# A change to a kernel

A Trainium2 kernel in raw Bass. Each change is traced through the code before it is run; then its result is given, and at the end why.

## The inputs

From the reference program:

~~~python
D_MODEL = 1024
BATCH = 1
SEQ = 512
DEPTH = 1
MIX_WIDTH = D_MODEL
HEAD_DIM = 64
ATT_WIDTH = MIX_WIDTH // 2
ATT_HEADS = ATT_WIDTH // HEAD_DIM
IDX_HEADS = 4
IDX_DIM = HEAD_DIM
TOPK_MAX = 256
Q_BLOCK = 128
ROPE_THETA = 10000.0
INDEXER_SCALE = (IDX_HEADS ** -0.5) * (IDX_DIM ** -0.5)
SSD_WIDTH = MIX_WIDTH - ATT_WIDTH
SSD_HEAD_DIM = 64
SSD_HEADS = SSD_WIDTH // SSD_HEAD_DIM
SSD_GROUPS = 2
D_STATE = 64
CONV_WIDTH = 4
CONV_CH = SSD_WIDTH + 2 * SSD_GROUPS * D_STATE
CHUNK = 128
N_GROUPS_MOE = 4
EXPERTS_PER_GROUP = 4
N_EXPERTS = N_GROUPS_MOE * EXPERTS_PER_GROUP
TOP_K_IN_GROUP = 2
EXPERT_FF = 256
ALPHA = (2 * DEPTH) ** 0.25
BETA = (8 * DEPTH) ** -0.25
LN_EPS = 1e-5
IN_SPLIT_SIZES = (ATT_WIDTH, HEAD_DIM, HEAD_DIM, IDX_HEADS * IDX_DIM, IDX_DIM, IDX_HEADS, SSD_WIDTH, CONV_CH, SSD_HEADS)
IN_WIDTH = sum(IN_SPLIT_SIZES)
IN_SPLIT_POINTS = tuple(int(v) for v in np.cumsum(IN_SPLIT_SIZES)[:-1])
BLOCK = 128
EPS = 1e-6
MLA_HEADS = 8
MLA_NOPE = 64
def setup_inputs(seed=0):
    out = dict(first_inputs(seed))
    for name, value in second_inputs(seed + 1).items():
        if name != "x":
            out[name + "_2"] = value
    return out
def setup_inputs(seed=0):
    import zlib
    import numpy as np
    out = dict(_drawn_inputs(seed))
    spreads = {}
    factors = {'conv_b': 2.947,
     'b_route_group': 4.511,
     'b_route_expert': 4.594,
     'norm_attn_2': 4.921,
     'b_gate_2': 14.94,
     'norm_ckv_2': 3.734,
     'q_norm_mla_2': 5.187,
     'k_norm_mla_2': 4.442,
     'q_norm_dil_2': 4.383,
     'k_norm_dil_2': 5.154,
     'b_router_group_2': 19.601,
     'b_router_expert_2': 30.57,
     'norm_ffn_2': 6.447}
    for name, (base, spread) in spreads.items():
        noise = np.random.default_rng([zlib.crc32(name.encode()), seed]).standard_normal(out[name].shape)
        drawn = base * np.exp(spread * noise) if base else spread * noise
        out[name] = jnp.asarray(drawn.astype(out[name].dtype))
    for name, factor in factors.items():
        out[name] = (out[name] * factor).astype(out[name].dtype)
    return out
~~~

## The kernel

This version passes the check below. Parts that the changes do not touch are left out, as marked.

~~~python
from contextlib import ExitStack, nullcontext
import numpy as np
import concourse.bass as bass
from concourse import mybir
F32 = mybir.dt.float32
BF16 = mybir.dt.bfloat16
F32R = mybir.dt.float32r
I32 = mybir.dt.int32
U32 = mybir.dt.uint32
ALU = mybir.AluOpType
ACT = mybir.ActivationFunctionType
AX = mybir.AxisListType.X
P = 128
SEQ = 512
TT = SEQ // P
DM = 1024
KD = DM // P
# ... lines 18 to 31 left out
FF = 256
E1, G1 = 16, 4
E2, G2 = 32, 4
S1, S2 = 96, 64
W_SLOTS = 4
SLOTS_2 = 7
def most_tiles(experts, slots):
    return experts + 2 * SEQ // slots
SLOTS1, SLOTS2 = S1 * most_tiles(E1, S1), S2 * most_tiles(E2, S2)
VECS = [("dt_bias", 8), ("a_log", 8), ("d_skip", 8), ("ssd_norm_w", 512), ("ln1_g", DM), ("ln1_b", DM),
        ("b1", G1 + E1), ("ln2_g", DM), ("ln2_b", DM), ("norm_attn", DM), ("norm_ckv", 256),
        ("q_norm_mla", 96), ("k_norm_mla", 96), ("q_norm_dil", 192), ("k_norm_dil", 192),
        ("b_gate", 2 * DM), ("norm_ffn", DM), ("b2", G2 + E2)]
# ... lines 45 to 112 left out
class Core:
    def __init__(self, nc, ctx, d):
        self.nc, self.ctx, self.d = nc, ctx, d
        self.uid = 0
        self.held = ExitStack()
# ... lines 118 to 120 left out
        self.chunks_loaded = 0
        self.gather_sems = [ctx.enter_context(nc.semaphore(f"gathered{i}")) for i in range(4 + 2 * TT)]
    def sem(self, name):
        self.uid += 1
        sem = self.held.enter_context(self.nc.semaphore(f"{name}_{self.uid}"))
        self.held_sems.append(sem)
        return sem
    def lasting_sem(self, name):
        return self.ctx.enter_context(self.nc.semaphore(name))
    def retire(self):
        old = self.held, self.held_sems
        self.held, self.held_sems = ExitStack(), []
        return old
    def sb(self, ctx, name, shape, dt=F32, side="left"):
        return ctx.enter_context(self.nc.sbuf_tensor(name, shape, dt, side=side))
    def ps(self, ctx, name, shape=(P, 512), dt=F32):
        return ctx.enter_context(self.nc.psum_tensor(name, list(shape), dt))
    def turned_rows(self, ctx, name):
        self.rows_held = ctx.enter_context(ExitStack())
# ... lines 140 to 143 left out
    def next_pieces(self, eng, split):
        n = self.chunks_loaded - 2
# ... lines 146 to 148 left out
    def load_chunk(self, sp, chunk):
        slot = self.chunks_loaded % 2
        kd, width = chunk.shape[1:]
        sp.dma_start(self.w[:, slot, 0:kd, 0:width], chunk).then_inc(self.w_in[slot], 16)
        self.chunks_loaded += 1
# ... lines 154 to 161 left out
    def vec(self, name):
        a, w = VEC_AT[name]
        return self.d["vecs"][:, a:a + w]
# ... lines 165 to 172 left out
def transpose_split(k, name, src, dst, blocks):
    nc = k.nc
    with ExitStack() as s:
# ... lines 176 to 200 left out
def transpose_tiles(k, name, src, dst, blocks):
    nc = k.nc
    with ExitStack() as s:
# ... lines 204 to 234 left out
def place_block1(k, ctx):
    with ExitStack() as over:
        k.sb(over, "consts_kept", [P, CONST_AT["upto"][0]])
        k.w1_over_consts = k.sb(over, "e2_w1_6a", [P, 5 * 2 * FF])
    k.consts = k.sb(k.ctx, "consts", [P, NCONST])
    k.consts_b = k.sb(k.ctx, "consts_b", [P, NCONST_B], BF16)
    k.x1 = k.sb(k.ctx, "x_res", [P, TT, DM])
    k.row_stats = k.sb(k.ctx, "row_stats", [P, TT, 2, 6])
    k.logits = k.sb(k.ctx, "logits", [P, TT, G2 + E2])
    with ExitStack() as over:
        k.w1_over_rows = [k.sb(over, f"e2_w1_{i}", [P, KD * 2 * FF]) for i in (2, 3)]
# ... lines 246 to 255 left out
def front(k, ctx):
# ... lines 257 to 271 left out
        for tt in tiles:
            ins = dve.max(best[:, tt], scores[tt][:])
        step(ins)
        for tt in tiles:
# ... lines 276 to 279 left out
    with ExitStack() as s:
# ... lines 281 to 311 left out
        with nc.Block() as block:
            @block.sync
            def _(sp):
# ... lines 315 to 320 left out
                sp.dma_start(k.ssd_vec[:, 24:536], k.vec("ssd_norm_w")).then_inc(vec_in, 16)
# ... lines 322 to 640 left out
def attention(k, name, units, out, lanes=2, stats=None, sync=None, aside=None, retired=None, shared=False, fill=0):
# ... lines 642 to 658 left out
    with ExitStack() as s:
# ... lines 660 to 688 left out
        with nc.Block() as block:
# ... lines 690 to 694 left out
            def _(pool):
# ... lines 696 to 698 left out
                if retired is not None:
                    for sem in retired[1]:
# ... lines 701 to 818 left out
    if retired is not None:
        retired[0].close()
def state_space(k, ctx):
# ... lines 822 to 826 left out
    with ExitStack() as s2:
# ... lines 828 to 958 left out
                    pool.tensor_tensor(At[:, u % 2], bc(k.c("after"), 1, 4), bc(A[:, c, 4 * g:4 * g + 4], 2, P),
                                       ALU.mult).then_inc(at_ready, 1)
# ... lines 961 to 1130 left out
def out_rows(k, name, src, xT, tmp, vecs, loads, router, lg, rows, finished, scale=None, gain_cols=None, early=None, over_rows=None):
    nc, x1 = k.nc, k.x1
    centred = gain_cols is None
    W = lg.shape[-1]
    q0, READY = k.chunks_loaded - 2, 4
    gain, shift = vecs
    with ExitStack() as s:
# ... lines 1138 to 1155 left out
        with nc.Block() as block:
            @block.sync
            def _(sp):
# ... lines 1159 to 1165 left out
                if early:
                    early(sp)
                for tt in range(TT):
# ... lines 1169 to 1172 left out
                    sp.dma_start(rows[tt * P:(tt + 1) * P, :], finished(tt)).then_inc(k.rows_stored, 16)
# ... lines 1174 to 1288 left out
            def _(dve):
# ... lines 1290 to 1307 left out
                def logits_of(tt):
                    dve.wait_ge(logits, max(TT - 1, tt + 1))
                    bank = logits_bank(tt)
                    if centred:
                        step(dve.tensor_tensor(lg[:, tt, :], bank, bv[:], ALU.add))
                    else:
                        step(dve.scalar_tensor_tensor(lg[:, tt, :], bank, m[:, 3, tt:tt + 1], bv[:], ALU.mult, ALU.add))
# ... lines 1315 to 1328 left out
                for tt in range(TT):
# ... lines 1330 to 1339 left out
                    else:
# ... lines 1341 to 1343 left out
                        dve.tensor_scalar(m[:, 1, tt:tt + 1], m[:, 0, tt:tt + 1], 1.0 / DM, EPS, ALU.mult,
# ... lines 1345 to 1371 left out
        for tt in range(TT):
# ... lines 1373 to 1377 left out
def project(k, name, lhsT, chunks, evac, ahead=0, then=(), after=None, turn=None, aside=None, aside_act=None, load=None, ready=0, prefill=False):
# ... lines 1379 to 1383 left out
    q0 = k.chunks_loaded - ahead
# ... lines 1385 to 1387 left out
    with ExitStack() as s:
# ... lines 1389 to 1481 left out
                            if b >= 2:
                                pe.wait_ge(turn_out, b - 1)
                            for tt in range(TT):
                                a = turn_src(b // 4, tt, b % 4)
                                ins = pe.transpose(tbanks[b % 2][0:a.shape[1], tt * P:(tt + 1) * P], a, k.c("ident"))
                            ins.then_inc(turned, 1)
            @block.vector
            def _(dve):
                step = Chain(dve, step_d)
                if aside:
                    aside(dve, step)
                for i in range(n):
                    for tt in range(TT):
                        if tt < TT - 1:
                            dve.wait_ge(done, i * (TT - 1) + tt + 1)
                        else:
                            dve.wait_ge(piece_done, kd * (i + 1))
                        evac(dve, step, i, tt, banks[(i * TT + tt) % NBANK]).then_inc(free, 1)
                        dve.wait_ge(free, i * TT + tt + 1)
                    if i < afters:
                        if first:
                            first(dve, step, i).then_inc(first_done, 1)
                        else:
                            dve.sem_inc(first_done, 1)
                        if last:
                            dve.wait_ge(middle_done, i + 1)
                            last(dve, step, i)
                            dve.sem_inc(finished, 1)
def expert_weights(k, name, ctx):
    w1 = [k.sb(ctx, f"{name}_w1_{i}", [P, KD * 2 * FF]) for i in range(W_SLOTS)]
    w2 = [k.sb(ctx, f"{name}_w2_{i}", [P, 2 * DM]) for i in range(W_SLOTS)]
    w1_in, w2_in = ([k.sem(f"{name}_{n}{i}") for i in range(W_SLOTS)] for n in ("w1", "w2"))
    return w1, w2, w1_in, w2_in
def first_loads(sp, weights, slots, w_gu, w_dn):
    w1, w2, w1_in, w2_in = weights
    for e in slots:
        sp.dma_start(w1[e][:], w_gu[e]).then_inc(w1_in[e], 16)
        sp.dma_start(w2[e][:], w_dn[e]).then_inc(w2_in[e], 16)
def route(k, name, E, G, S, lg, ctx, loads, retired, rows, x_in):
    nc = k.nc
    PG, NT, W = E // G, most_tiles(E, S), G + E
    J = -(-SEQ // S) - 1
    k.gate = k.sb(ctx, f"{name}_gate", [P, 2, TT])
    k.slot = k.sb(ctx, f"{name}_slot", [P, 2, TT], U32)
    GROUPS = 2 if 2 * S == P else 1
    k.tok_of = k.sb(ctx, f"{name}_tok_of", [GROUPS * S, NT], U32)
    parts = rows.rearrange("t (m f) -> (t m) f", m=GROUPS)
    k.xg = [k.sb(ctx, f"{name}_xg{i}", [GROUPS * S, DM // GROUPS]) for i in range(2)]
    k.y_of = k.sb(ctx, f"{name}_y_of", [P, NT], U32) if 2 * S == P else None
    k.exp_of = k.sb(ctx, f"{name}_exp_of", [1, NT - E], I32)
    k.used = k.sb(ctx, f"{name}_used", [1, 1], I32)
    with ExitStack() as s:
        (group_max, group_sum, group_p, first_max, second_max, gap, gap_exp, pair_sum, share, key_max) = (
            k.sb(s, f"{name}_{n}", [P, TT]) for n in ("gmax", "gsum", "gp", "max1", "max2", "gap", "gapexp", "psum",
                                                      "share", "keymax"))
        g_diff, g_exp, g_key, g_hot = (k.sb(s, f"{name}_g{i}", [P, TT, G]) for i in range(4))
        mine, key, hot1, rest, hot2 = (k.sb(s, f"{name}_e{i}", [P, TT, PG]) for i in range(5))
        wide = k.sb(s, f"{name}_wide", [P, TT, G, PG])
        OH = k.sb(s, f"{name}_oh", [P, 2, TT, G, PG])
        picked = k.sb(s, f"{name}_picked", [P, 2, TT, E])
        M, ones, before = (k.sb(s, f"{name}_{n}", shape, BF16) for n, shape in (("m", [P, TT, E]), ("ones", [P, P]),
                                                                              ("before", [P, P])))
        full = k.sb(s, f"{name}_full", [P, J])
        above = k.sb(s, f"{name}_above", [P, E, J])
        past = k.sb(s, f"{name}_past", [P, 2, TT, J])
        extra, cum, base, zero = (k.sb(s, f"{name}_{n}", [P, E]) for n in ("extra", "cum", "base", "zero"))
        cmp = k.sb(s, f"{name}_cmp", [1, NT - E, E])
        tef = k.sb(s, f"{name}_tef", [1, NT - E])
        pos, q, over, tile, own, r, slotf = (k.sb(s, f"{name}_{n}", [P, 2, TT]) for n in ("pos", "q", "over", "tile",
                                                                                         "own", "r", "slotf"))
        ohr = k.sb(s, f"{name}_ohr", [P, 2, TT, S])
        ohj = k.sb(s, f"{name}_ohj", [P, 2, TT, NT])
        empty = k.sb(s, f"{name}_empty", [P, NT])
        rbank, totals, tbank = (k.ps(s, f"{name}_{n}") for n in ("rbank", "totals", "tbank"))
        (step_d, diff_ready, exp_ready, m_ready, rank_done, oh_ready, tok_done, bits_ready, xg_ready, tok_ready) = (
            k.sem(f"{name}_{n}") for n in ("step", "diff", "exp", "mready", "rank", "oh", "tok", "bits", "xg", "tokready"))
# ... lines 1558 to 1564 stand in the diff
                for sem in retired[1]:
                    pool.sem_clear(sem)
                for x in k.xg:
                    pool.memset(x[:], 0.0).then_inc(xg_ready, 1)
                pool.wait_ge(k.rows_stored, 16 * TT)
                pool.wait_ge(xg_ready, 2)
                pool.wait_ge(tok_ready, 1)
                for b in range(2):
                    pool.indirect_dma_start(k.xg[b][:], None, parts, bass.IndirectOffsetOnAxis(
                        ap=k.tok_of[:, b:b + 1], axis=0), bounds_check=GROUPS * SEQ - 1, oob_is_err=False).then_inc(x_in[b], 16)
            @block.tensor
            def _(pe):
                pe.wait_ge(bits_ready, 3)
                pe.wait_ge(m_ready, 1)
                flat = M[:].rearrange("p t e -> p (t e)")
                for tt in range(TT):
                    pe.matmul(totals[:, 0:E], ones[:], M[:, tt, :], start=(tt == 0), stop=(tt == TT - 1))
                pe.matmul(rbank[:, 0:TT * E], before[:], flat, start=True, stop=False)
                for tt in range(1, TT):
                    ins = pe.matmul(rbank[:, tt * E:TT * E], ones[:], flat[:, 0:(TT - tt) * E], start=False, stop=(tt == TT - 1))
                ins.then_inc(rank_done, 1)
                for j in range(2 * TT):
                    i, tt = divmod(j, TT)
                    if tt == 0:
                        pe.wait_ge(oh_ready, i + 1)
                    for g in range(1 if k.y_of is None else 2):
                        ins = pe.matmul(tbank[g * S:(g + 1) * S, 0:NT], ohr[:, i, tt, :], ohj[:, i, tt, :], start=(j == 0),
                                        stop=(j == 2 * TT - 1))
                ins.then_inc(tok_done, 1)
            @block.scalar
            def _(act):
                act.activation(ones[:], k.c("ones"), ACT.Copy).then_inc(bits_ready, 1)
                act.activation(before[:], k.c("before"), ACT.Copy).then_inc(bits_ready, 1)
                act.activation(full[:], k.c("iota")[:, 1:J + 1], ACT.Copy, scale=float(S)).then_inc(bits_ready, 1)
                act.wait_ge(diff_ready, 1)
                act.activation(g_exp[:], g_diff[:], ACT.Exp).then_inc(exp_ready, 1)
                act.wait_ge(diff_ready, 2)
                act.activation(gap_exp[:], gap[:], ACT.Exp).then_inc(exp_ready, 1)
            @block.vector
            def _(dve):
                step = Chain(dve, step_d)
                def first_best(x, best, down, key, onehot, n):
                    step(dve.reduce_max(best[:], x, AX))
                    step(dve.tensor_tensor(key, x, bc(best[:], 2, n), ALU.is_equal))
                    step(dve.tensor_tensor(key, key, down, ALU.mult))
                    step(dve.reduce_max(key_max[:], key, AX))
                    step(dve.tensor_tensor(onehot, key, bc(key_max[:], 2, n), ALU.is_equal))
                def down(n):
                    return bc(k.c("down")[:, P - n:P], 1, TT)
                def choose(i, hot):
                    step(dve.tensor_tensor(OH[:, i], bc(g_hot[:], 3, PG), bc(hot[:], 2, G), ALU.mult))
                step(dve.memset(zero[:], 0.0))
                gl = lg[:, :, 0:G]
                first_best(gl, group_max, down(G), g_key[:], g_hot[:], G)
                dve.tensor_tensor(g_diff[:], gl, bc(group_max[:], 2, G), ALU.subtract).then_inc(diff_ready, 1)
                step(dve.tensor_tensor(wide[:], lg[:, :, G:W].rearrange("p t (g e) -> p t g e", g=G),
                                       bc(g_hot[:], 3, PG), ALU.mult))
                step(dve.reduce_sum(mine[:], wide[:].rearrange("p t g e -> p t e g"), AX))
                first_best(mine[:], first_max, down(PG), key[:], hot1[:], PG)
                step(dve.scalar_tensor_tensor(rest[:], hot1[:], NEG, mine[:], ALU.mult, ALU.add))
                first_best(rest[:], second_max, down(PG), key[:], hot2[:], PG)
                choose(0, hot1)
                choose(1, hot2)
                flat = OH[:].rearrange("p i t g e -> p i t (g e)")
                dve.tensor_tensor(M[:], flat[:, 0], flat[:, 1], ALU.add).then_inc(m_ready, 1)
                dve.tensor_tensor(gap[:], second_max[:], first_max[:], ALU.subtract).then_inc(diff_ready, 1)
                both, pairs = OH[:].rearrange("p i t g e -> p (i t) (g e)"), picked[:].rearrange("p i t e -> p (i t) e")
                step(dve.tensor_tensor(pairs, both, bc(k.c("iota")[:, 0:E], 1, 2 * TT), ALU.mult))
                step(dve.reduce_sum(own[:], picked[:], AX))
                dve.wait_ge(bits_ready, 3)
                dve.wait_ge(rank_done, 1)
                step(dve.tensor_tensor(above[:], bc(totals[:, 0:E], 2, J), bc(full[:], 1, E), ALU.is_gt))
                step(dve.reduce_sum(extra[:], above[:], AX))
                step(dve.tensor_tensor_scan(cum[:], extra[:], zero[:], 0.0, ALU.add, ALU.add))
                step(dve.scalar_tensor_tensor(base[:], cum[:], E - 1.0, extra[:], ALU.add, ALU.subtract))
# ... lines 1640 to 1646 left out
                step(dve.tensor_scalar(over[:], q[:], 1.0, None, ALU.min))
                step(dve.tensor_tensor(tile[:], tile[:], own[:], ALU.subtract))
                step(dve.tensor_tensor(tile[:], tile[:], over[:], ALU.mult))
# ... lines 1650 to 1682 left out
    retired[0].close()
# ... lines 1684 to 1688 left out
def experts(k, name, E, S, x_in, rows, w_gu, w_dn, out_rows, weights, late, tail):
    nc = k.nc
    NT, R = most_tiles(E, S), W_SLOTS
    w1, w2, w1_in, w2_in = weights
    with ExitStack() as s:
# ... lines 1694 to 1699 left out
        y = [k.sb(s, f"{name}_y{i}", [S, DM]) for i in range(2)]
# ... lines 1701 to 1735 left out
        with nc.Block() as block:
            @block.sync
            def _(sp):
                used = sp.value_load(k.used[0:1, 0:1], min_val=E, max_val=NT)
                def load(e, i, b):
                    t = R * i + b
                    sp.wait_ge(gu_done, t - (R - 1))
                    sp.dma_start(w1[b][:], w_gu[bass.ds(e, 1)].rearrange("a p n -> (a p) n")).then_inc(w1_in[b], 16)
                    sp.wait_ge(w2_lo, t - (R - 1))
                    sp.dma_start(w2[b][:], w_dn[bass.ds(e, 1)].rearrange("a p n -> (a p) n")).then_inc(w2_in[b], 16)
# ... lines 1746 to 1750 left out
                first_loads(sp, weights, late, w_gu, w_dn)
# ... lines 1752 to 1759 left out
            def _(pool):
                used = pool.value_load(k.used[0:1, 0:1], min_val=E, max_val=NT)
                def tile(i, b, more):
                    t = R * i + b
                    if not isinstance(t, int) or t >= 2:
# ... lines 1765 to 1768 left out
                        pool.indirect_dma_start(xg[b % 2][:], None, rows, bass.IndirectOffsetOnAxis(
# ... lines 1770 to 1776 left out
            def _(pe):
# ... lines 1778 to 1787 left out
                def half(t, b, bank, n, signal):
                    for m in range(FF // P):
                        for c in range(KD):
                            for g in range(2):
                                w = c * 2 * FF + (n + m) * P + g * HD
                                ins = pe.matmul(bank[b % 2][g * HD:(g + 1) * HD, m * S:(m + 1) * S], w1[b][:, w:w + HD],
# ... lines 1794 to 1806 left out
                def tile(i, b, more):
                    t = R * i + b
                    pe.wait_ge(w1_in[b], 16 * i + 16)
# ... lines 1810 to 1818 left out
                    half(t, b, ubank, FF // P, gu_done)
# ... lines 1820 to 1826 left out
            def _(dve):
# ... lines 1828 to 1840 left out
                def tile(i, b, more):
# ... lines 1842 to 1846 left out
                    dve.tensor_tensor(w2_part(k.xl, b, 0), w2[b][:].rearrange("p (q n) -> p q n", q=4),
# ... lines 1848 to 1865 left out
            def _(act):
# ... lines 1867 to 1872 left out
                def take_y(i, b):
# ... lines 1874 to 1880 left out
                    act.dma_start(out_rows[bass.ds(t * S, S), :], y[b % 2][:]).then_inc(y_out[b % 2], 16)
                def tile(i, b, more):
# ... lines 1883 to 1889 left out
                    act.wait_ge(w2_in[b], 16 * i + 16)
                    if not isinstance(t, int) or t >= 2:
                        act.wait_ge(y_done, t - 1)
                    act.activation(w2_part(k.xh, b, 0), w2[b][:].rearrange("p (q n) -> p q n", q=4),
# ... lines 1894 to 1908 left out
def experts_moving(k, name, E, S, x_in, rows, w_gu, w_dn, out_rows, weights, late, tail):
    nc = k.nc
    w1, w2, w1_in, w2_in = weights
    NT, R = most_tiles(E, S), len(w1)
    slot = Slots(E, NT, R, 4)
    GROUPS, SLOTS = P // S, out_rows.shape[0]
    U = GROUPS * S
    FG = FF // GROUPS
    YG = DM // GROUPS
    with ExitStack() as s:
# ... lines 1919 to 1941 left out
        def parts_of(b):
            if not isinstance(w1[b], list):
                return [(w1[b], 0)]
            return [(part, sum(x.shape[1] for x in w1[b][:i])) for i, part in enumerate(w1[b])]
# ... lines 1946 to 1949 left out
        parts = rows.rearrange("t (m f) -> (t m) f", m=GROUPS)
# ... lines 1951 to 1953 left out
        halves = out_rows.rearrange("s (m f) -> (s m) f", m=GROUPS)
        with nc.Block() as block:
            @block.sync
            def _(sp):
                used = sp.value_load(k.used[0:1, 0:1], min_val=E, max_val=NT)
                def load(e, t):
                    b, u = slot.of[t], slot.last[t]
                    sp.wait_ge(gu_done, u + 1)
                    for part, a in parts_of(b):
                        n = part.shape[1]
                        sp.dma_start(part[:], w_gu[bass.ds(e, 1), :, a:a + n].rearrange("a p n -> (a p) n")).then_inc(w1_in[b], 16)
                    sp.wait_ge(y_done, u + 1)
                    sp.dma_start(w2[b][:], w_dn[bass.ds(e, 1)].rearrange("a p n -> (a p) n")).then_inc(w2_in[b], 16)
# ... lines 1967 to 2006 left out
            def _(pe):
# ... lines 2008 to 2033 left out
                def down(t):
                    b = slot.of[t]
                    pe.wait_ge(w2_in[b], 16 * slot.turn[t] + 16)
# ... lines 2037 to 2039 left out
                    for m in range(2):
                        for c in range(2):
                            ins = pe.matmul(ybank[t % 2][m * S:(m + 1) * S, :], hT[:, c * S:(c + 1) * S],
                                            w2[b][:, c * DM + m * 512:c * DM + (m + 1) * 512], start=(c == 0), stop=(c == 1))
                    ins.then_inc(y_done, 1)
                def tile(t, more):
                    b = slot.of[t]
                    pe.wait_ge(w1_in[b], 16 * len(parts_of(b)) * (slot.turn[t] + 1))
# ... lines 2048 to 2116 left out
class Combine:
    def __init__(self, k, name, out_rows, room, x, out):
        self.k, self.out_rows, self.x, self.out = k, out_rows, x, out
        self.rows = [room[j // 4][:, j % 4 * DM:(j % 4 + 1) * DM] for j in range(2 * TT)]
# ... lines 2121 to 2125 left out
    def gather(self, pool):
        pool.wait_ge(self.stored, 1)
        for j in range(2 * TT):
            tt, i = divmod(j, 2)
            pool.indirect_dma_start(self.rows[j], None, self.out_rows, bass.IndirectOffsetOnAxis(
                ap=self.k.slot[:, i, tt:tt + 1], axis=0)).then_inc(self.row_in[j], 16)
    def add(self, dve):
        x = self.x
        for tt in range(TT):
            for i in range(2):
                j = 2 * tt + i
                dve.wait_ge(self.row_in[j], self.row_base[j] + 16)
                dve.scalar_tensor_tensor(x[:, tt, :], self.rows[j], self.k.gate[:, i, tt:tt + 1], x[:, tt, :],
# ... lines 2139 to 2141 left out
        for tt in range(TT):
# ... lines 2143 to 2145 left out
class CombineAndNorm:
    def __init__(self, k, name, out_rows, room, scale, vecs, then):
        self.k, self.out_rows, self.scale, self.then = k, out_rows, scale, then
        self.rows = [room[j // 4][:, j % 4 * DM:(j % 4 + 1) * DM] for j in range(2 * TT)]
# ... lines 2150 to 2158 left out
    def load(self, sp):
        for i, n in enumerate(("ln2_g", "ln2_b")):
            sp.dma_start(self.vecs[:, i, :], self.k.vec(n)).then_inc(self.vec_in, 16)
# ... lines 2162 to 2168 left out
    def gather(self, pool):
        pool.wait_ge(self.stored, 1)
        for j in range(2 * TT):
            tt, i = divmod(j, 2)
            pool.indirect_dma_start(self.rows[j], None, self.out_rows, bass.IndirectOffsetOnAxis(
                ap=self.k.slot[:, i, tt:tt + 1], axis=0)).then_inc(self.row_in[j], 16)
    def scale_rows(self, act):
        for tt in range(TT):
            act.activation(self.k.x1[:, tt, :], self.k.x1[:, tt, :], ACT.Copy, scale=self.scale).then_inc(self.scaled, 1)
    def turn(self, pe, banks, idle):
        for tt in range(TT):
# ... lines 2180 to 2184 left out
            for b in range(KD):
                ins = pe.transpose(banks[tt % 2][b // 4][:, b % 4 * P:(b % 4 + 1) * P],
                                   self.rows[2 * tt + 1][:, b * P:(b + 1) * P], self.k.c("ident"))
# ... lines 2188 to 2192 left out
    def roots(self, act, banks):
# ... lines 2194 to 2197 left out
        def square(tt):
            act.wait_ge(self.x_done, tt + 1)
            act.activation(self.rows[2 * tt], self.k.x1[:, tt, :], ACT.Square, accum_out=m[:, 3, tt:tt + 1]).then_inc(
                self.squared, 1)
        def scaled_row(tt):
# ... lines 2203 to 2205 left out
            act.activation(self.rows[2 * tt + 1], self.k.x1[:, tt, :], ACT.Copy, scale=m[:, 6, tt:tt + 1]).then_inc(
# ... lines 2207 to 2216 left out
        for tt in range(1, TT):
# ... lines 2218 to 2223 left out
    def add(self, dve, banks):
        k, m = self.k, self.m
        step, x = Chain(dve, self.step_d), k.x1
        def mean_square(tt):
            dve.wait_ge(self.squared, tt + 1)
            dve.tensor_scalar(m[:, 4, tt:tt + 1], m[:, 3, tt:tt + 1], 1.0 / DM, EPS, ALU.mult, ALU.add).then_inc(
# ... lines 2230 to 2240 left out
        for tt in range(TT):
            dve.wait_ge(self.scaled, tt + 1)
            for i in range(2):
                j = 2 * tt + i
                dve.wait_ge(self.row_in[j], self.row_base[j] + 16)
                dve.scalar_tensor_tensor(x[:, tt, :], self.rows[j], k.gate[:, i, tt:tt + 1], x[:, tt, :],
# ... lines 2247 to 2254 left out
            step(dve.scalar_tensor_tensor(self.rows[2 * tt], x[:, tt, :], self.mv[:, tt, 0:1], self.vecs[:, 0, :],
# ... lines 2256 to 2260 left out
            dve.scalar_tensor_tensor(x[:, tt, :], self.rows[2 * tt], m[:, 2, tt:tt + 1], self.vecs[:, 1, :],
# ... lines 2262 to 2279 left out
def angles(k, dve, step, pi32, pos, work, cos, sin):
# ... lines 2281 to 2284 left out
    ang, turns, over = work
# ... lines 2286 to 2292 left out
    step(dve.tensor_scalar(over[:], cos[:], float(np.pi), -2 * float(np.pi), ALU.is_gt, ALU.mult))
    step(dve.tensor_tensor(cos[:], cos[:], over[:], ALU.add))
    step(dve.tensor_scalar(cos[:], cos[:], EDGE, -EDGE, ALU.min, ALU.max))
    return dve.tensor_scalar(sin[:], sin[:], EDGE, -EDGE, ALU.min, ALU.max)
def latent_projections(k, v, qT, kT):
# ... lines 2298 to 2303 left out
    first_chunk = k.chunks_loaded - 2
    wh, wl = k.w_ring
    with ExitStack() as s:
# ... lines 2307 to 2343 left out
        with nc.Block() as block:
            @block.sync
            def _(sp):
                sp.dma_start(pi32[:], d["positions"]).then_inc(vec_in, 16)
                sp.dma_start(ckv_gain[:], k.vec("norm_ckv")).then_inc(vec_in, 16)
# ... lines 2349 to 2422 left out
            def _(pool):
# ... lines 2424 to 2434 left out
                C, S = bc(cos[:, 3], 1, 4), bc(sin[:, 3], 1, 4)
# ... lines 2436 to 2619 left out
def latent_attention(k):
    nc, d = k.nc, k.d
    with ExitStack() as s:
# ... lines 2623 to 2627 left out
        for tt in order:
# ... lines 2629 to 2633 left out
        retired = k.retire()
        attention(k, "mlaatt", units, lambda g: k.o_mla[:, order[g], :].rearrange("p (h d) -> p h d", h=8), lanes=1,
                  retired=retired, fill=4)
DIL_ORDER = (1, 2, 0)
FOLD = 4
# ... lines 2639 to 2642 left out
def dilated_attention(k, ctx):
    nc, d = k.nc, k.d
    NG, NU = len(DIL), TT * 8
    with ExitStack() as s:
# ... lines 2647 to 2661 left out
        for turn, g in enumerate(DIL_ORDER):
            fold = DIL[g][1] > 1
            with ExitStack() as s1:
# ... lines 2665 to 2673 left out
                project(k, f"dil{g}", lhs, dil_chunks(d, turn), lambda *a: take(*a, turn, nat), ahead=2,
                        load=None if turn else load_gains, ready=4, then=dil_chunks(d, turn + 1)[0:2], after=head_rms(k, s1, f"dilnorm{g}", 2, head),
                        turn=(2, lambda i, tt, b: nat[:, i, tt, b * P:(b + 1) * P], lambda i, b: qkT[:, 4 * i + b, :]))
                units = []
                for tt in range(TT):
                    lo = tt if fold else max(0, tt - 1)
                    for h in range(8):
                        r = slice(HD * (h % 2), HD * (h % 2) + HD)
                        if fold:
                            masks = [(slope4[:, h, :], dfold[:, g - 1, :], 0, P)]
                        else:
                            masks = [(slope[:, h, :], dlo[:, 2 * P - (tt + 1 - lo) * P:], 0, (tt + 1 - lo) * P)]
                        units.append(dict(q=qkT[r, h // 2, tt * P:(tt + 1) * P],
                                          keys=qkT[r, 4 + h // 2, lo * P:(tt + 1) * P], masks=masks,
                                          values=[nat[:, 2, b, h * HD:(h + 1) * HD] for b in range(lo, tt + 1)]))
                def store(sp, out_free, g=g):
                    rows = d["folded"][g - 1].rearrange("(l j) n -> l j n", j=FOLD)
                    for j in range(TT):
                        sp.wait_ge(out_free, j + 1)
                        sp.dma_start(rows[:, j, :], o_raw[:, g, j, :]).then_inc(folded_out, 16)
                def load_back(sp, out_free):
                    sp.wait_ge(folded_out, 2 * TT * 16)
                    for f in (1, 2):
                        sp.dma_start(o_raw[:, f], d["folded"][f - 1].rearrange("(t p) n -> p t n", p=P)).then_inc(
                            folded_in, 16)
                retired = None if turn == 1 else k.retire()
                attention(k, f"dilatt{g}", units, lambda t: o_raw[:, g, t, 0:512].rearrange("p (h d) -> p h d", h=8),
                          stats=[lambda j, count=1, a=a: o_raw[:, g, j // 8, a + j % 8:a + j % 8 + 2 * count - 1:2]
                                 for a in (512, 520)],
                          sync=store if fold else load_back, retired=retired, fill=4)
def merged_branches(k, ctx):
    nc = k.nc
    NG = len(DIL)
    o_raw = k.o_raw
    nmax, den = (o_raw[:, :, :, a:a + 8] for a in (512, 520))
    diff, e, part = (k.sb(ctx, f"merge_{n}", [P, NG, TT, 8]) for n in ("diff", "e", "part"))
    least, total, inv = (k.sb(ctx, f"merge_{n}", [P, TT, 8]) for n in ("least", "total", "inv"))
    tmp = k.sb(ctx, "merge_tmp", [P, 512])
    diff_ready, e_ready = k.sem("merge_diff"), k.sem("merge_e")
    def weights(act):
        act.wait_ge(diff_ready, 1)
        act.activation(e[:], diff[:], ACT.Exp).then_inc(e_ready, 1)
    def merge(dve, step):
        dve.wait_ge(k.folded_in, 2 * 16)
        step(dve.tensor_tensor(least[:], nmax[:, 0], nmax[:, 1], ALU.min))
        step(dve.tensor_tensor(least[:], least[:], nmax[:, 2], ALU.min))
        for g in range(NG):
            ins = dve.tensor_tensor(diff[:, g], least[:], nmax[:, g], ALU.subtract)
            if g < NG - 1:
                step(ins)
        ins.then_inc(diff_ready, 1)
        dve.wait_ge(e_ready, 1)
        for g in range(NG):
            step(dve.tensor_tensor(part[:, g], e[:, g], den[:, g], ALU.mult))
        step(dve.reduce_sum(total[:], part[:].rearrange("p g t h -> p t h g"), AX))
        step(dve.reciprocal(inv[:], total[:]))
        for g in range(NG):
            step(dve.tensor_tensor(e[:, g], e[:, g], inv[:], ALU.mult))
        for tt in range(TT):
            o = k.o_dil[:, tt, :].rearrange("p (h d) -> p h d", h=8)
            t3 = tmp[:].rearrange("p (h d) -> p h d", h=8)
            for g in range(NG):
                w = bc(e[:, g, tt, :], 2, HD)
                x = o_raw[:, g, tt, 0:512].rearrange("p (h d) -> p h d", h=8)
                step(dve.tensor_tensor(t3 if g else o, x, w, ALU.mult))
                if g:
                    step(dve.tensor_tensor(o, o, t3, ALU.add))
    return merge, weights
def second_block(k):
    nc, d = k.nc, k.d
    stage, last = ExitStack(), k.ctx.enter_context(ExitStack())
    k.sb(stage, "block2_w_room", [P, 2, KD, 512])
    k.sb(stage, "block2_ring_room", [P, 2, 4, 512])
    with ExitStack() as s:
        branches, folds = ExitStack(), ExitStack()
# ... lines 2749 to 2754 stand in the diff
            bg_in = k.sem("gate_bias_in")
            def load_bias(sp):
                sp.dma_start(bg[:], k.vec("b_gate")).then_inc(bg_in, 16)
            def half(i):
                return gates[:, i // 2, :, i % 2 * 512:(i % 2 + 1) * 512]
            def add_bias(dve, step, i, tt, bank):
                if (i, tt) == (0, 0):
                    dve.wait_ge(bg_in, 16)
                return dve.tensor_tensor(half(i)[:, tt], bank[:], bg[:, i * 512:(i + 1) * 512], ALU.add)
            def sigmoid(act, i):
                return act.activation(half(i), half(i), ACT.Sigmoid)
            merge, weights = merged_branches(k, s1)
            project(k, "gates", k.xs_lhs, columns(d["w_gates"], 512), add_bias, ahead=2,
                    then=columns(d["w_o_mla"], 512), after=(4, None, sigmoid, None), aside=merge, aside_act=weights, load=load_bias,
                    ready=4, prefill=True)
        folds.close()
        turned = ExitStack()
        oT = [k.sb(turned, f"oT_{x}", [P, 8, SEQ], F32R) for x in ("hi", "lo")]
        transpose_split(k, "oT", lambda tt, b: (k.o_mla if b < 4 else k.o_dil)[:, tt, (b % 4) * P:(b % 4 + 1) * P],
                        lambda b: tuple(x[:, b, :] for x in oT), 8)
        follow = [columns(d["w_o_dil"], 512), columns(d["w_out2"], 512)]
        def gated(dve, step, j, tt, bank, i):
            x, y = (gates[:, n, tt, j * 512:(j + 1) * 512] for n in (i, 0))
# ... lines 2778 to 2784 stand in the diff
                    lambda dve, step, j, tt, bank: gated(dve, step, j, tt, bank, i), ahead=2, then=follow[i],
                    ready=4, prefill=True)
        turned.close()
        branches.close()
        lg = k.logits
        early = [[k.sb(last, f"e2_{n}_{i}", [P, size], side="right") for i in range(2)]
                 for n, size in (("w1", KD * 2 * FF), ("w2", 2 * DM))]
        gain_cols = k.sb(s, "ffn_gain_t", [P, KD])
        k.rows_stored = k.lasting_sem("r2_rows_stored")
        w1_in, w2_in = ([k.lasting_sem(f"e2_{n}{i}") for i in range(SLOTS_2)] for n in ("w1", "w2"))
        spare = k.w[:, 1 - (k.chunks_loaded - 2) % 2].rearrange("p c n -> p (c n)")
        gain = spare[:, 0:DM]
# ... lines 2797 to 2808 stand in the diff
    stage.close()
    k.rows_held.close()
# ... lines 2811 to 2828 stand in the diff
        w1.append([k.w1_over_consts, k.sb(s, "e2_w1_6b", [P, 3 * 2 * FF])])
        experts_moving(k, "e2", E2, S2, k.gather_sems[2:4], d["rows"], d["gu2"], d["dn2"], slots, weights, late,
                       Combine(k, "c2", slots, w1[2:4], k.x1, d["out"]))
def first_block(k):
    nc, d = k.nc, k.d
    with ExitStack() as s:
        place_block1(k, s)
        k.weight_buffers(s, "block1")
        front(k, s)
        state_space(k, s)
        att = k.sb(s, "att1", [P, TT, 512])
        units, retired = [], k.retire()
        bias_step, bias_ready = k.sem("bias_step"), k.sem("bias_ready")
        order = (2, 1, 0, 3)
        for tt in order:
            w = (tt + 1) * P
            for h in range(H1):
                r = slice(HD * (h % 2), HD * (h % 2) + HD)
                units.append(dict(q=k.ropeT[r, h // 2, tt * P:w], keys=k.ropeT[r, 4, 0:w],
                                  masks=[(k.cb("ident_b"), k.key_bias[:, tt, 0:w], 0, w)],
                                  values=[k.v[:, b, 0:HD] for b in range(tt + 1)]))
        units[(TT - 1) * H1]["wait"] = (bias_ready, 1)
        def best_of_last(dve, st):
            n = st - (st + 1) // 4
            if st % 4 == 3 or n >= k.best_rounds:
                return
            k.best_round(dve, Chain(dve, bias_step, 2 * n))
            if n == k.best_rounds - 1:
                k.last_biases(dve).then_inc(bias_ready, 1)
        blank_out, x_nat_in = k.sem("blank_out"), k.sem("x_nat_in")
        def load_beside(sp, out_free):
            for chunk in columns(d["w_out"], 512):
                k.load_chunk(sp, chunk)
            sp.dma_start(k.x1[:], d["x_nat"]).then_inc(x_nat_in, 16)
            sp.wait_ge(x_nat_in, 16)
            first = min(E1 * S1, E2 * S2)
            spare = d["slots"][first:, :].rearrange("(n p) (a f) -> n p a f", p=P, f=256)
            for i in range(spare.shape[0]):
                sp.dma_start(spare[i], bc(k.blank[:], 1, DM // 256)).then_inc(blank_out, 16)
            sp.wait_ge(blank_out, 16 * spare.shape[0])
        attention(k, "dsa", units, lambda g: att[:, order[g], :].rearrange("p (h d) -> p h d", h=8),
                  sync=load_beside, aside=best_of_last, retired=retired, shared=True)
        cat = lambda tt, b: att[:, tt, b * P:(b + 1) * P] if b < 4 else k.y[:, tt, (b - 4) * P:(b - 3) * P]
        lg = k.logits[:, :, 0:G1 + E1]
        k.rows_stored = k.lasting_sem("r1_rows_stored")
        free = k.xbcT[:].rearrange("p c n -> p (c n)")
        gain, shift = free[:, 0:DM], free[:, DM:2 * DM]
        out_rows(k, "out1", cat, k.w[:, (k.chunks_loaded - 2) % 2], k.sz[:].rearrange("p (a t) n -> p a (t n)", a=2),
                 (gain, shift), [(gain, k.vec("ln1_g")), (shift, k.vec("ln1_b"))], (d["w_route1"], k.vec("b1")), lg,
                 d["rows"], lambda tt: k.x1[:, tt, :], scale=ALPHA)
    s, retired = ExitStack(), k.retire()
    with ExitStack() as early:
        k.weight_buffers(early, "block2")
# ... lines 2882 to 2888 stand in the diff
                                                  mla_chunks(d)[0:2]))
def program(nc, d):
    with ExitStack() as ctx:
        k = Core(nc, ctx, d)
        first_block(k)
        second_block(k)
def lay_out(a):
    f = np.float32
    A = {n: np.asarray(v) for n, v in a.items()}
    L = {n: (v[0] if v.ndim > 1 else v) for n, v in A.items() if n not in ("x", "positions_2")}
    o = {}
    x = A["x"][0]
    o["x_nat"] = x.reshape(TT, P, DM).transpose(1, 0, 2)
    o["xT"] = x.T.reshape(KD, P, SEQ).transpose(1, 0, 2)
    w = L["w_in"]
    rows = lambda m: m.reshape(-1, P, m.shape[1]).transpose(1, 0, 2)
    q, kk, vv, iq, ik, iw, z, xbc, dt = np.split(w, np.cumsum([512, 64, 64, 256, 64, 4, 512, 768]), axis=1)
    spare = np.zeros((DM, P - FEW), f)
    cols = np.concatenate([q, kk, kk, iq, ik, ik, xbc, vv, iw, dt, spare], axis=1)
    o["w_in_t"] = cols.reshape(KD, P, -1, P).transpose(2, 1, 0, 3).reshape(-1, P, KD * P)
    o["w_z"] = rows(z)
    cw = np.concatenate([L["conv_w"], L["conv_b"][None]], 0)
    o["convw"] = cw.reshape(5, 6, P).transpose(2, 1, 0)
    o["w_out"] = rows(L["w_out"])
    o["w_route1"] = rows(np.concatenate([L["w_route_group"], L["w_route_expert"]], 1))
    def expert(wg, wu, wd, groups=1):
        E = wg.shape[0]
        parts = [m.reshape(E, DM, groups, 1, FF // groups) for m in (wg, wu)]
        gu = np.concatenate(parts, 3).reshape(E, KD, P, 2 * FF).transpose(0, 2, 1, 3).reshape(E, P, -1)
        return gu, wd.reshape(E, 2, P, DM).transpose(0, 2, 1, 3).reshape(E, P, -1)
    o["gu1"], o["dn1"] = expert(L["w_gate"], L["w_up"], L["w_down"])
    o["gu2"], o["dn2"] = expert(L["w_gate_2"], L["w_up_2"], L["w_down_2"], P // S2)
    v = {"b1": np.concatenate([L["b_route_group"], L["b_route_expert"]]),
         "b2": np.concatenate([L["b_router_group_2"], L["b_router_expert_2"]])}
    for n, width in VECS:
        if n not in v:
            v[n] = L[n] if n in L else L[n + "_2"]
    flat = np.concatenate([np.asarray(v[n]).reshape(-1) for n, _ in VECS])
    o["vecs"] = np.broadcast_to(flat[None], (P, NVEC))
    w2 = L["w_in_2"]
    o["w_mla"] = rows(w2[:, 0:MLA_COLS])
    o["w_dil"] = rows(w2[:, MLA_COLS:MLA_COLS + 9 * 512])
    o["w_gates"] = rows(w2[:, MLA_COLS + 9 * 512:])
    o["w_ukv"] = rows(L["w_ukv_2"])
    o["w_o_mla"], o["w_o_dil"], o["w_out2"] = rows(L["w_o_mla_2"]), rows(L["w_o_dil_2"]), rows(L["w_out_2"])
    o["w_route2"] = rows(np.concatenate([L["w_router_group_2"], L["w_router_expert_2"]], 1))
    o["attn_gain_t"] = L["norm_attn_2"].reshape(KD, P).T
    o["ffn_gain_t"] = L["norm_ffn_2"].reshape(KD, P).T
    o["positions"] = A["positions_2"][0].reshape(TT, P).T.astype(np.int32)
    o["consts"], o["consts_b"] = constants()
    return {n: np.ascontiguousarray(m) for n, m in o.items()}
def kernel(**inputs):
    import concourse.bacc as bacc
    from concourse.bass_utils import run_bass_kernel_spmd
    nc = bacc.Bacc("TRN2", target_bir_lowering=False, num_devices=1)
    arrays = {f"in_{n}": m for n, m in lay_out(inputs).items()}
    d = {n[3:]: nc.dram_tensor(n, m.shape, mybir.dt.from_np(m.dtype), kind="ExternalInput").ap()
         for n, m in arrays.items()}
    d["consts_b"] = d["consts_b"].bitcast(BF16)
    d["rows"] = nc.dram_tensor("token_rows", (SEQ, DM), F32, kind="Internal").ap()
    d["slots"] = nc.dram_tensor("slot_rows", (max(SLOTS1, SLOTS2), DM), F32, kind="Internal").ap()
    d["folded"] = nc.dram_tensor("folded_rows", (2, SEQ, 528), F32, kind="Internal").ap()
    d["out"] = nc.dram_tensor("out", (SEQ, DM), F32, kind="ExternalOutput").ap()
    program(nc, d)
    r = run_bass_kernel_spmd(nc, [arrays], core_ids=[0])
    return r.results[0]["out"].reshape(1, SEQ, DM)
~~~

## The check

Each version is built for the chip and then run in the instruction-level simulator with its race detector on. The run must end, and the outputs must be finite and agree with the reference within bounds. A version can fail by a data race, a semaphore race, a deadlock, NaN or inf, wrong values, a read of memory that it has not written, or a refusal by the build. The simulator fills memory that was never written with NaN and refuses most reads of bytes that still belong to an earlier tile.

## Change 1, to the kernel above

~~~diff
--- before.py
+++ after.py
@@ -1558,7 +1558,6 @@
         with nc.Block() as block:
             @block.sync
             def _(sp):
-                sp.wait_ge(k.rows_stored, 16 * TT)
                 loads(sp)
             @block.gpsimd
             def _(pool):
@@ -2749,6 +2748,8 @@
         k.o_mla, k.o_dil = (k.sb(branches, n, [P, TT, 512], side="right") for n in ("o_mla", "o_dil"))
         latent_attention(k)
         dilated_attention(k, folds)
+        with ExitStack() as over:
+            w1_over_gates = k.sb(over, "e2_w1_4", [P, KD * 2 * FF])
         gates = k.sb(s, "gates", [P, 2, TT, DM])
         with ExitStack() as s1:
             bg = k.sb(s1, "gate_bias", [P, 2 * DM])
@@ -2778,7 +2779,7 @@
             ins = dve.tensor_tensor(x, x, bank[:], ALU.mult)
             if i:
                 step(ins)
-                ins = dve.tensor_tensor(y, y, x, ALU.add)
+                ins = dve.tensor_tensor(x, x, y, ALU.add)
             return ins
         for i, n in enumerate(("w_o_mla", "w_o_dil")):
             project(k, n, lambda tt, c: tuple(x[:, 4 * i + c, tt * P:(tt + 1) * P] for x in oT), columns(d[n], 512),
@@ -2797,12 +2798,13 @@
         def load_early(sp):
             first_loads(sp, early + [w1_in, w2_in], range(2), d["gu2"], d["dn2"])
             sp.dma_start(k.w1_over_consts[:], d["gu2"][6][:, 0:5 * 2 * FF]).then_inc(w1_in[6], 16)
+            sp.dma_start(w1_over_gates[:], d["gu2"][4]).then_inc(w1_in[4], 16)
         def load_over_rows(sp):
             for e in (2, 3):
                 sp.dma_start(k.w1_over_rows[e - 2][:], d["gu2"][e]).then_inc(w1_in[e], 16)
-        out_rows(k, "out2", lambda tt, b: gates[:, 0, tt, b * P:(b + 1) * P], k.w[:, (k.chunks_loaded - 2) % 2],
+        out_rows(k, "out2", lambda tt, b: gates[:, 1, tt, b * P:(b + 1) * P], k.w[:, (k.chunks_loaded - 2) % 2],
                  spare[:, DM:2 * DM].unsqueeze(1), (gain, None), [(gain, k.vec("norm_ffn"))],
-                 (d["w_route2"], k.vec("b2")), lg, d["rows"], lambda tt: gates[:, 0, tt, :],
+                 (d["w_route2"], k.vec("b2")), lg, d["rows"], lambda tt: gates[:, 1, tt, :],
                  gain_cols=(gain_cols[:], d["ffn_gain_t"]),
                  early=load_early,
                  over_rows=load_over_rows)
@@ -2811,18 +2813,21 @@
     with ExitStack() as s:
         for i in (2, 3):
             k.sb(s, f"e2_w1_room_{i}", [P, KD * 2 * FF])
-        w1 = early[0] + k.w1_over_rows + [k.sb(s, f"e2_w1_{i}", [P, KD * 2 * FF]) for i in range(4, SLOTS_2 - 1)]
-        w2 = early[1] + [k.sb(s, f"e2_w2_{i}", [P, 2 * DM]) for i in range(2, SLOTS_2)]
+        w1_5 = k.sb(s, "e2_w1_5", [P, KD * 2 * FF])
+        w2_4, w2_5, w2_2, w2_3 = (k.sb(s, f"e2_w2_{i}", [P, 2 * DM]) for i in (4, 5, 2, 3))
+        k.sb(s, "e2_w1_room_4", [P, KD * 2 * FF])
+        w1 = early[0] + k.w1_over_rows + [w1_over_gates, w1_5]
+        w2 = early[1] + [w2_2, w2_3, w2_4, w2_5, k.sb(s, "e2_w2_6", [P, 2 * DM])]
         weights = w1, w2, w1_in, w2_in
         def rest_of_loads(sp):
-            for e in (2, 3):
+            for e in (2, 3, 4):
                 sp.dma_start(w2[e][:], d["dn2"][e]).then_inc(w2_in[e], 16)
-            first_loads(sp, weights, range(4, 5), d["gu2"], d["dn2"])
             sp.dma_start(w1[5][:], d["gu2"][5]).then_inc(w1_in[5], 16)
+            sp.dma_start(w2[5][:], d["dn2"][5]).then_inc(w2_in[5], 16)
+            sp.wait_ge(k.rows_stored, 16 * TT)
+            sp.dma_start(w2[6][:], d["dn2"][6]).then_inc(w2_in[6], 16)
         def late(sp):
-            sp.dma_start(w2[5][:], d["dn2"][5]).then_inc(w2_in[5], 16)
             sp.dma_start(w1[6][1][:], d["gu2"][6][:, 5 * 2 * FF:]).then_inc(w1_in[6], 16)
-            sp.dma_start(w2[6][:], d["dn2"][6]).then_inc(w2_in[6], 16)
         slots = d["slots"][0:SLOTS2, :]
         route(k, "r2", E2, G2, S2, lg, s, rest_of_loads,
               k.retire(), d["rows"], k.gather_sems[2:4])
@@ -2882,7 +2887,10 @@
     weights = expert_weights(k, "e1", s)
     with s:
         vecs = (k.sb(s, "ln2_vecs", [P, 2, DM]), k.sb(s, "attn_gain_t", [P, KD]), k.sb(s, "ln2_mv", [P, TT, 2]), k.sb(s, "ln2_m", [P, 7, TT]))
-        route(k, "r1", E1, G1, S1, lg, s, lambda sp: first_loads(sp, weights, range(2), d["gu1"], d["dn1"]), retired,
+        def first_two_loads(sp):
+            sp.wait_ge(k.rows_stored, 16 * TT)
+            first_loads(sp, weights, range(2), d["gu1"], d["dn1"])
+        route(k, "r1", E1, G1, S1, lg, s, first_two_loads, retired,
               d["rows"], k.gather_sems[0:2])
         experts(k, "e1", E1, S1, k.gather_sems[0:2], d["rows"], d["gu1"], d["dn1"], d["slots"][0:SLOTS1, :], weights,
                 range(2, W_SLOTS), CombineAndNorm(k, "c1", d["slots"][0:SLOTS1, :], weights[0][2:4], ALPHA, vecs,
~~~

### Trace

1. Hunks in order.
 - `route`: the sync queue loses `sp.wait_ge(k.rows_stored, 16 * TT)` ahead of `loads(sp)`.
 - `second_block`: `e2_w1_4` is reserved in a short-lived stack, then `gates` is allocated on the same stack position.
 - `gated`: the sum lands in `x`, not `y`.
 - `load_early`: gains a DMA into `w1_over_gates`, adding 16 to `w1_in[4]`.
 - `out_rows` call: source and `finished` move from `gates[:, 0]` to `gates[:, 1]`.
 - Final stage: new order of `e2_w1_5`, `e2_w2_4/5/2/3`, `e2_w1_room_4`, `e2_w2_6`; `rest_of_loads` and `late` are redistributed.
 - Block 1: `first_two_loads` carries the wait for `r1`.

2. `gated`. `x, y = (gates[:, n, tt, ...] for n in (i, 0))`. For i=0, x and y are both `gates[:, 0]`, and x is multiplied by the bank. For i=1, x is `gates[:, 1]`; it is multiplied, `step(ins)` orders that, then `x = x + y`. The sum is the same value, now in half 1. Both `out_rows` operands name half 1. Nothing printed reads half 0 afterwards. Values agree, and the SBUF fp32 operands are legal on the Vector engine.

3. Sizes per partition. `gates` is 2*4*1024*4 = 32 KiB, so half 0 is 16 KiB and half 1 is 16 KiB, with 4 KiB for each tt. `e2_w1_4` is 4096*4 = 16 KiB, exactly half 0. The early DMA into it is issued in the `out_rows` block. Half 0 was last read by the vector engine in the `w_o_dil` project block, an earlier block. The new early write touches none of the bytes that `out_rows` reads.

4. Does `e2_w1_room_4` cover the same bytes as `w1_over_gates`? Call the left-stack point under `w1_over_rows` zero. Under `gates` lie the stage rooms, 2*8*512*4 = 32 KiB plus 2*4*512*4 = 16 KiB, and whatever `rows_held` holds. The `rows_held` lines are left out. Its size must be 32 KiB if the two `w1_over_rows` buffers cover it. Then `gates` starts at 32+48 = 80 KiB. In the final stage the rooms for 2 and 3 take 0-32, `w1_5` 32-48, the four w2 buffers 48-80, and room_4 80-96. The reservation matches. `e2_w2_6` is then 96-104 KiB, on `gates[:, 1]` tt 0 and 1. That agrees with its load being placed after the `rows_stored` wait.

5. Semaphore counts for the moved loads. `w1_in[4]` gets 16 from `load_early`, and `pe.wait_ge(w1_in[b], 16 * len(parts_of(b)) * ...)` asks for 16. `w1_in[6]` gets 16 early and 16 in `late`, against 32. `w1_in[5]` and every `w2_in[2..6]` get 16 once. No load is missing or doubled, and the semaphores come from `lasting_sem`, so `retire` does not clear them.

6. Are the loads ahead of the wait safe? `w2[2]`, `w2[3]`, `w2[4]`, `w1[5]` and `w2[5]` lie in 32-80 KiB, the former weight chunk and ring rooms. Row stores read 96-112 KiB. Nothing in flight from the printed stores touches 32-80. The removed wait does no harm for these DMAs.

7. What else in `route` now lies over `gates[:, 1]`? The stores are `sp.dma_start(rows[tt * P:(tt + 1) * P, :], finished(tt)).then_inc(k.rows_stored, 16)`. They read tt=0 from 96-100, tt=1 from 100-104, tt=2 from 104-108 and tt=3 from 108-112 KiB. The final stage's weight buffers end at 104 KiB, the same end as before (64+40). `route` allocates on the same stack `s` from there: `k.gate` 32 B, `k.slot` 32 B, `k.tok_of` 48*4 = 192 B. Next come `k.xg[0]` and `k.xg[1]` at 512*4 = 2 KiB each, covering about 104.25-108.25 KiB. After these come `y_of`, `exp_of`, `used` and the vector scratch (`gmax`, `g_diff`, `wide`, `OH` and so on), through and beyond 112 KiB.

8. In the earlier version the stores read half 0 at 80-96 KiB, and this scratch sat on half 1, which was idle. Now it sits on the source of stores 2 and 3. Is there a wait between them? Pool executes `for x in k.xg: pool.memset(x[:], 0.0).then_inc(xg_ready, 1)` and only then `pool.wait_ge(k.rows_stored, 16 * TT)`. Both memsets, over tt=2 and the first bytes of tt=3, come before the wait. The vector engine starts `step(dve.memset(zero[:], 0.0))` and `first_best(...)` and never waits on `rows_stored`. The scalar engine's copies into `ones`, `before` and `full` do not either.

9. Could the block boundary close it? Engines leaving the `out_rows` block have issued the stores. The Trainium skill's DMA page says that only the full completion semaphore shows a transfer has landed, and DMAs run on their own engines. The only semaphore of these stores is `rows_stored`, a lasting one whose printed waits are in `route` and its callers, which suggests the stores stay in flight across the boundary. The tail of `out_rows` is left out, so a wait there cannot be excluded. However, the new `rest_of_loads` still waits before writing `w2[6]`, as though none existed.

10. Does the finding depend on the inferred base? `w1_over_gates` must equal room_4 for `w1[4]` to be safe. Half 1 then directly follows room_4, `w2_6` covers its first 8 KiB, and route scratch covers its last 8 KiB. If the base differed, room_4 would not protect `w1[4]`, a worse fault. Either case leaves a conflict.

11. Block 1: `first_two_loads` waits `16 * TT` before the same loads as before. Same order, no change.

12. Weighing. The values, counts, space and the early load over half 0 hold. The fault met first is in `route("r2")`: Pool memsets of `k.xg`, and vector and scalar scratch writes, go to bytes that the tt=2 and tt=3 row stores may still be reading, with no wait between. The forecast is a data race between a DMA read of `gates[:, 1]` and an engine write to the `r2` tiles. Wrong rows would be only a consequence, met later.

Verdict before the run: it fails with a data race (chance of passing: 10 in 100).

### Result

The version read memory that it had not written, or went out of bounds.

~~~text
RuntimeError: Attempt to read data for sbuf tensor gates (id: 210) accessed memory that's potentially conflicting with
  - r2_xg1 (line 135, 
~~~

## Trying a fix

Steps 7 and 8 found it: `gates` (id 210) is the source of a row store, and `r2_xg1` is the Pool memset tile. The message is cut after `line 135,`. Pool, vector and scalar all need the `rows_stored` wait before their first writes in `route`.

~~~diff
--- before.py
+++ after.py
@@ -1564,7 +1564,7 @@
                 for sem in retired[1]:
                     pool.sem_clear(sem)
+                pool.wait_ge(k.rows_stored, 16 * TT)
                 for x in k.xg:
                     pool.memset(x[:], 0.0).then_inc(xg_ready, 1)
-                pool.wait_ge(k.rows_stored, 16 * TT)
                 pool.wait_ge(xg_ready, 2)
                 pool.wait_ge(tok_ready, 1)
@@ -1593,4 +1593,5 @@
             @block.scalar
             def _(act):
+                act.wait_ge(k.rows_stored, 16 * TT)
                 act.activation(ones[:], k.c("ones"), ACT.Copy).then_inc(bits_ready, 1)
                 act.activation(before[:], k.c("before"), ACT.Copy).then_inc(bits_ready, 1)
@@ -1613,4 +1614,5 @@
                 def choose(i, hot):
                     step(dve.tensor_tensor(OH[:, i], bc(g_hot[:], 3, PG), bc(hot[:], 2, G), ALU.mult))
+                dve.wait_ge(k.rows_stored, 16 * TT)
                 step(dve.memset(zero[:], 0.0))
                 gl = lg[:, :, 0:G]
~~~

All three engines that write `route` tiles now start after the full count of 64, so no store can still read `gates[:, 1]`. The sync queue keeps its early loads. The stores were issued in an earlier block and depend on none of these waits, so no deadlock follows, and no space changes. The remaining risk is a second conflict in the weight loads ahead of the wait, whose placement rests on left-out allocations. Chance of passing: 86 in 100.

The patched version passed the check.

The run confirms that ordering first writes in `route` after the stores clears the fault; it was not run on a chip. The early sync-queue loads stay. It adds more order than needed: block 1 waits too, and scratch work no longer overlaps the stores. "all need" is false of the scalar engine on step 7's layout: `ones`, `before` and `full` lie past half 1, and `g_exp` and `gap_exp` follow the vector wait through `diff_ready`.

## Why change 1 failed

The check refuses most reads of bytes that belong to another tile: here Pool's memset of `r2_xg1` had written bytes of `gates` before a row store read them, and `rows_stored` is the stores' only printed completion signal. The passing kernel had the same early memsets but stored from half 0, which on step 4's layout lay under w2 buffers loaded after the wait. A chip could be harmed: the Trainium skill's DMA page says only the full semaphore shows completion, so zeros could enter `d["rows"]`.

The trace in hindsight. Steps 7 and 8 reached the cause. The miss is step 12, "The forecast is a data race". It assumed that an unordered overlap is always reported as a race, while the printed check also lists refused reads of bytes that belong to another tile.

Step 8 overreaches as well. On its own layout `picked` ends past 112 KiB, so `zero`, `ones`, `before` and `full` lie outside half 1. The early writes that hit it are Pool's memsets, vector scratch such as `gmax` and `g_diff`, and the scalar engine's `g_exp` and `gap_exp`. Step 12's "vector and scalar scratch writes" is therefore true, though step 8 names the wrong tiles for the scalar engine.

Step 10's "Either case leaves a conflict" was asserted without computing another base. The patched version passed without moving any tile, so no second fault showed in the early weight loads.

To carry over. When a change moves the source of stores still in flight, lay the next stage's scratch over the new source in bytes and find each write that is not ordered after the full completion of the stores, also on engines that have no wait on them at all. If the two are different tensors, expect that the simulator may refuse the late read as another tile's bytes instead of reporting a race.
